# A change to a kernel

A Trainium2 kernel in raw Bass. Each change is traced through the code before it is run; then its result is given, and at the end why.

## The inputs

From the reference program:

~~~python
D_MODEL = 1024
BATCH = 1
SEQ = 256
DEPTH = 2
DEC_BATCH = 8
DEC_SEQ = 16
PAST_LEN = 512
CHUNK = 64
QBLK = 128
N_MIXERS = 2
N_MLA = (DEPTH + 1) // 2
N_RET = DEPTH // 2
MLA_HEADS = D_MODEL // 128
QK_NOPE = 128
QK_ROPE = 64
V_HEAD = 128
Q_LORA = 3 * D_MODEL // 8
KV_LORA = D_MODEL // 4
MLA_SCALE = (QK_NOPE + QK_ROPE) ** -0.5
RET_HEADS = 4
RET_DK = D_MODEL // RET_HEADS
RET_DV = 2 * D_MODEL // RET_HEADS
FFN_DIM = 256 * ((8 * D_MODEL // 3 + 255) // 256)
EPS = 1e-6
ROPE_THETA = 10000.0
kernel_name = 'mla_retention_macaron_stream_step'
_drawn_inputs = setup_inputs
def setup_inputs(seed: int = 0) -> dict:
    key = jax.random.key(seed)
    ks = iter(jax.random.split(key, 40))
    D, F = D_MODEL, FFN_DIM
    def nrm(shape, scale=1.0):
        return jax.random.normal(next(ks), shape, jnp.float32) * scale
    def gain(shape):
        return 1.0 + 0.01 * jax.random.normal(next(ks), shape, jnp.float32)
    return {
        'x_prompt': nrm((BATCH, SEQ, D)),
        'x_sample': nrm((DEC_BATCH, DEC_SEQ, D)),
        'cache_ckv': nrm((N_MLA, DEC_BATCH, PAST_LEN, KV_LORA)),
        'cache_kpe': nrm((N_MLA, DEC_BATCH, PAST_LEN, QK_ROPE)),
        'state_ret': nrm((N_RET, DEC_BATCH, RET_HEADS, RET_DK, RET_DV)),
        'norm_ffn1': gain((DEPTH, D)),
        'w_ffn1_gate': nrm((DEPTH, D, F), D ** -0.5),
        'w_ffn1_up': nrm((DEPTH, D, F), D ** -0.5),
        'w_ffn1_down': nrm((DEPTH, F, D), F ** -0.5),
        'norm_mix': gain((DEPTH, D)),
        'w_dq': nrm((N_MLA, D, Q_LORA), D ** -0.5),
        'q_norm': gain((N_MLA, Q_LORA)),
        'w_uq': nrm((N_MLA, Q_LORA, MLA_HEADS * (QK_NOPE + QK_ROPE)), Q_LORA ** -0.5),
        'w_dkv': nrm((N_MLA, D, KV_LORA + QK_ROPE), D ** -0.5),
        'kv_norm': gain((N_MLA, KV_LORA)),
        'w_uk': nrm((N_MLA, KV_LORA, MLA_HEADS, QK_NOPE), KV_LORA ** -0.5),
        'w_uv': nrm((N_MLA, KV_LORA, MLA_HEADS, V_HEAD), KV_LORA ** -0.5),
        'w_o_mla': nrm((N_MLA, MLA_HEADS * V_HEAD, D), (MLA_HEADS * V_HEAD) ** -0.5),
        'w_ret_in': nrm((N_RET, D, 2 * RET_HEADS * RET_DK + 2 * RET_HEADS * RET_DV), D ** -0.5),
        'ret_gn': gain((N_RET, RET_HEADS * RET_DV)),
        'w_ret_out': nrm((N_RET, RET_HEADS * RET_DV, D), (RET_HEADS * RET_DV) ** -0.5),
        'norm_ffn2': gain((DEPTH, D)),
        'w_ffn2_gate': nrm((DEPTH, D, F), D ** -0.5),
        'w_ffn2_up': nrm((DEPTH, D, F), D ** -0.5),
        'w_ffn2_down': nrm((DEPTH, F, D), F ** -0.5),
        'norm_final': gain((D,)),
    }
def setup_inputs(seed=0):
    import zlib
    import numpy as np
    out = dict(_drawn_inputs(seed))
    spreads = {}
    factors = {'norm_ffn1': 6.905,
     'norm_mix': 3.635,
     'q_norm': 8.0,
     'kv_norm': 5.83,
     'ret_gn': 64.0,
     'norm_ffn2': 21.911,
     'norm_final': 31.365}
    for name, (base, spread) in spreads.items():
        noise = np.random.default_rng([zlib.crc32(name.encode()), seed]).standard_normal(out[name].shape)
        drawn = base * np.exp(spread * noise) if base else spread * noise
        out[name] = jnp.asarray(drawn.astype(out[name].dtype))
    for name, factor in factors.items():
        out[name] = (out[name] * factor).astype(out[name].dtype)
    return out
~~~

## The kernel

This version passes the check below. Parts that the changes do not touch are left out, as marked.

~~~python
from contextlib import ExitStack
import concourse.bass as bass
import numpy as np
from concourse import mybir
from concourse.alu_op_type import AluOpType as ALU
F32 = mybir.dt.float32
F32R = mybir.dt.float32r
ACT = mybir.ActivationFunctionType
AX = mybir.AxisListType
P = 128
D_MODEL, SEQ, DEPTH, DEC_BATCH, DEC_SEQ, PAST_LEN = 1024, 256, 2, 8, 16, 512
CHUNK, QBLK = 64, 128
MLA_HEADS, NOPE, ROPE, Q_LORA, KV_LORA = D_MODEL // 128, 128, 64, 3 * D_MODEL // 8, D_MODEL // 4
MLA_SCALE = (NOPE + ROPE) ** -0.5
RET_HEADS = 4
RET_DK, RET_DV = D_MODEL // RET_HEADS, 2 * D_MODEL // RET_HEADS
FFN_DIM = 256 * ((8 * D_MODEL // 3 + 255) // 256)
EPS = 1e-6
ROPE_THETA = 10000.0
T = SEQ + DEC_BATCH * DEC_SEQ
TT = T // P
KD = D_MODEL // P
KF = FFN_DIM // P
KQ = Q_LORA // P
KV = KV_LORA // P
SLOT = 2 * KD * P
UQ = 2 * (NOPE + ROPE)
HALF = KF // 2
GAINS = [("norm_ffn1", 0), ("norm_mix", 0), ("norm_ffn2", 0), ("norm_ffn1", 1), ("norm_mix", 1), ("norm_ffn2", 1),
         ("norm_final", None), ("q_norm", 0), ("kv_norm", 0), ("ret_gn", 0)]
FINAL_GAIN = 3 * DEPTH * KD
# ... lines 32 to 38 stand in the diff
def stream_kernel(nc, a, out):
    ctx = ExitStack()
    with ctx:
        def sb(name, shape, dt=F32, where=ctx):
            return where.enter_context(nc.sbuf_tensor(name, shape, dt))
        def tile(t, i, n=T):
            flat = t[:, :, :].rearrange("p k n -> p (k n)")
            return flat[:, i * n:(i + 1) * n] if isinstance(i, int) else flat[:, bass.ds(i * n, n)]
        def gain(i):
            return gains[:, i:i + 1] if isinstance(i, int) else gains[:, bass.ds(i, 1)]
        sems = {}
        def sem(name):
# ... lines 51 to 63 stand in the diff
        rsb = sb("rsb", [P, T + TT])
        var = sb("var", [P, T])
# ... lines 66 to 72 stand in the diff
        gate_ps, up_ps, down_ps, norm_ps, misc_ps = bank[0:2], bank[2:4], bank[4:6], bank[6], bank[7]
        with ExitStack() as r:
            AH = sb("AH", [P, KF, T], F32R, r)
            AL = sb("AL", [P, KF, T], F32R, r)
            gs = sb("gs", [P, 2, T], F32, r)
            si = sb("si", [P, 2, T], F32, r)
            au = sb("au", [P, 2, T], F32, r)
            Y = sb("Y", [P, KD, T], F32, r)
            ys = sb("ys", [P, 4, 4], F32, r)
            offset_x2 = sb("offset_x2", [P, 48], F32, r)
            X2H = sb("X2H", [P, KD, T], F32R, r)
            X2L = sb("X2L", [P, KD, T], F32R, r)
        y_rows = Y[:, :, :].rearrange("p k n -> p (k n)").rearrange("p (t n) -> p t n", t=TT)
        y_acc = ((down_ps[0], down_ps[1]), (norm_ps, misc_ps), (gate_ps[0], up_ps[0]))
        y_squares = [x[:, :, :].rearrange("p e n -> p (e n)")[:, 0:HN] for x in (gs, si)]
        raw_in = [sem("raw_in0"), sem("raw_in1")]
        hi_done, lo_done, multiplied = sem("hi_done"), sem("lo_done"), sem("multiplied")
        def load(sp, c, s, pieces):
            if not (isinstance(c, int) and c < 2):
                sp.wait_ge(lo_done, c - 1)
            for (lo, hi), src in pieces:
                dst = RAW[:, s, lo:hi].rearrange("p (k n) -> p k n", n=src.shape[2])
                sp.dma_start(dst, src).then_inc(raw_in[s], 16)
# ... lines 96 to 102 left out
        def split_hi(act, c, s, turn, width):
# ... lines 104 to 106 left out
            for dst, src in cuts(s, width):
                ins = act.activation(dst(WH), src, ACT.Copy)
            ins.then_inc(hi_done, 1)
        def split_lo(dve, c, s, width):
            dve.wait_ge(hi_done, c + 1)
            for dst, src in cuts(s, width):
                ins = dve.tensor_tensor(dst(WL), src, dst(WH).bitcast(F32), ALU.subtract)
# ... lines 114 to 134 left out
        def norm_tile_act(act, s, m, g, base=0, xh=XH):
            act.wait_ge(sem(f"x_ready{s}"), m + (base + 1))
            act.activation(tile(xh, m), tile(X, m), ACT.Copy, scale=g).then_inc(sem("xh"), 1)
        def norm_tile_dve(dve, s, m, g, xh=XH, xl=XL):
            dve.wait_ge(sem("xh"), m + (KD * s + 1))
            dve.scalar_tensor_tensor(tile(xl, m), tile(X, m), g, tile(xh, m).bitcast(F32),
                                     ALU.mult, ALU.subtract).then_inc(sem("xl"), 1)
        def norm_sums_pool(pool, s, base=0, tiles=KD):
            pool.wait_ge(sem(f"x_ready{s}"), base + 1)
            pool.tensor_tensor(acc[:, :], X[:, 0, :], X[:, 0, :], ALU.mult).then_inc(sem("acc"), 1)
            with pool.Fori(1, tiles) as m:
                pool.wait_ge(sem(f"x_ready{s}"), m + (base + 1))
                pool.wait_ge(sem("acc"), m + KD * s)
                pool.tensor_tensor(sq[:, 0, :], tile(X, m), tile(X, m), ALU.mult).then_inc(sem("sq"), 1)
                pool.wait_ge(sem("sq"), m + (KD - 1) * s)
                pool.tensor_tensor(acc[:, :], acc[:, :], sq[:, 0, :], ALU.add).then_inc(sem("acc"), 1)
        def square_act(act, s, m):
            if m >= 3:
                act.wait_ge(sem("acc"), KD * s + m - 1)
            act.activation(sq[:, m % 2, :] if m else acc[:, :], X[:, m, :], ACT.Square).then_inc(sem("sq" if m else "acc"), 1)
# ... lines 155 to 168 left out
            pe.wait_ge(sem("acc_lo"), s + 1)
            ps = sum_bank(s)
            pe.matmul(ps[:, 0:T], ones_r[:, :], acch[:, :], start=True, stop=False)
            pe.matmul(ps[:, 0:T], ones_r[:, :], accl[:, :], start=False, stop=True).then_inc(sem("sum_done"), 1)
        def norm_root_act(act, s):
            act.wait_ge(sem("eps_set"), 1)
            act.wait_ge(sem("sum_done"), s + 1)
            act.activation(var[:, :], sum_bank(s)[:, 0:T], ACT.Sqrt, bias=root_y[:, 3:4], scale=1.0 / D_MODEL)\
                .then_inc(sem("root_done"), 1)
        def norm_root_dve(dve, s):
            dve.wait_ge(sem("root_done"), s + 1)
            dve.reciprocal(rsb[:, 0:T], var[:, :]).then_inc(sem("rs"), 1)
        KS = KD // 2
        ON_ACT = 1
        def piece(W, k):
            return W[:, k // KS, (k % KS) * 4 * P:(k % KS + 1) * 4 * P]
        def is_last(k):
            return k % KS == KS - 1
# ... lines 187 to 193 stand in the diff
                if k >= ON_ACT:
                    load_frames(sp, k)
                if is_last(k):
                    for c in (0, 1):
                        sp.dma_start(piece(RAW, k)[:, c * 2 * P:(c + 1) * 2 * P], a["w_first"][:, k, c * 2 * P:(c + 1) * 2 * P])\
                          .then_inc(raw_in[s], 16)
                else:
                    sp.dma_start(piece(RAW, k), a["w_first"][:, k, :]).then_inc(sem(f"x_in{k}" if k else "piece_in"), 16)
# ... lines 202 to 208 stand in the diff
            act.activation(piece(WH, k), piece(RAW, k), ACT.Copy).then_inc(hi_done if is_last(k) else sem("piece_hi"), 1)
        def piece_lo(dve, k):
            dve.wait_ge(*((hi_done, k // KS + 1) if is_last(k) else (sem("piece_hi"), pieces_before(k) + 1)))
# ... lines 212 to 218 stand in the diff
                act.activation(Y[:, k, :] if k else acc[:, :], X[:, k, :], ACT.Square).then_inc(sem("sq" if k else "acc"), 1)
            for k in range(KD):
                piece_hi(act, k)
                if k == 0:
                    continue
                if k == 1:
                    act.wait_ge(sem("xh"), 1)
                if is_last(k):
                    act.wait_ge(sem(f"x_in{k}"), 16)
                act.activation(XH[:, k, :], X[:, k, :], ACT.Copy, scale=gain(k)).then_inc(sem("xh"), 1)
            for k in range(KS):
                square(k)
            split_hi(act, 2, 0, 1, SLOT)
            for k in range(KS, KD):
                square(k)
            sum_hi_act(act, 0)
            split_hi(act, 3, 1, 1, SLOT)
            norm_root_act(act, 0)
        def start_pool(pool):
            pool.memset(ones, 1.0).then_inc(sem("ones_set"), 1)
            pool.memset(root_y[:, 3:4], EPS).then_inc(sem("eps_set"), 1)
        def start_dve(dve):
            def add(k):
# ... lines 242 to 248 stand in the diff
                piece_lo(dve, k)
                norm_tile_dve(dve, 0, k, gain(k))
            for k in range(1, KS):
                add(k)
            split_lo(dve, 2, 0, SLOT)
            for k in range(KS, KD):
                add(k)
            sum_lo_dve(dve, 0)
            split_lo(dve, 3, 1, SLOT)
            norm_root_dve(dve, 0)
        N_DOWN = KF // 2
        class Ffn:
            def __init__(self, f, li, which, s, c0, next_widths, xh=XH, xl=XL, banks_free=0, root_later=False):
                self.root_later = root_later
                self.xh, self.xl, self.banks_free = xh, xl, banks_free
                self.f, self.s, self.c0, self.c1 = f, s, c0, c0 + KF
                self.first, self.last = c0 == 0, s + 1 == N_NORMS - 1
                self.down_width = SLOT if self.last else HALF * P
                self.a_scale = 0.5 if self.last else 1.0
                self.first_banks = ((down_ps[0], down_ps[1]), (norm_ps, misc_ps)) if self.first else tuple(zip(gate_ps, up_ps))
                self.wg = a[f"w_ffn{which}_gate"][li].rearrange("(k p) n -> p k n", p=P)
                self.wu = a[f"w_ffn{which}_up"][li].rearrange("(k p) n -> p k n", p=P)
                self.wd = a[f"w_ffn{which}_down"][li].rearrange("(k p) n -> p k n", p=P)
# ... lines 272 to 305 left out
            def pe_start(self, pe):
                for k in range(KD):
                    s, last = k // KS, k == KD - 1
                    for n, (W, x) in enumerate(((WH, XH), (WL, XH), (WH, XL))):
# ... lines 310 to 316 left out
                        for j, banks in enumerate(self.first_banks):
                            for part, ps in enumerate(banks):
# ... lines 319 to 325 left out
            def pe(self, pe):
                def gate_pair(i, first):
                    unused = self.first and isinstance(i, int) and i == 1
                    for j in (0, 1):
                        s = (self.c0 + j) % 2
                        pe.wait_ge(lo_done, self.c0 + j + 2 * i + 1)
                        for part, ps in ((0, gate_ps[j]), (1, up_ps[j])):
                            if unused and j == 1 and part == 0:
                                pe.wait_ge(sem("root_done"), 1)
# ... lines 335 to 339 left out
                            if first and j == 0 and part == 0:
                                for tiles in (range(KD - 2), range(KD - 2, KD)):
                                    for k in tiles:
                                        pe.wait_ge(sem("xh"), KD * self.s + k + 1)
                                        pe.matmul(ps[:, 0:T], w(WH, k), self.xh[:, k, :], start=(k == 0), stop=False)
                                    for k in tiles:
                                        pe.matmul(ps[:, 0:T], w(WL, k), self.xh[:, k, :], start=False, stop=False)
                                    if self.last and tiles[0]:
                                        self.turn_frames(pe, 0, 0)
                                    for k in tiles:
# ... lines 350 to 366 left out
                def down_pair(i, first):
                    for mm_ in (0, 1):
                        for j in (0, 1):
# ... lines 370 to 375 left out
                            for k in range(HALF):
# ... lines 377 to 379 left out
                                mm = product(pe, down_ps[mm_][:, 0:T], w, k, AH[:, kk, :], AL[:, kk, :],
# ... lines 381 to 388 left out
            def turn_frames(self, pe, t, half):
                for k in range(HN // P):
                    pe.matmul(y_acc[t][half][:, k * P:(k + 1) * P], X[:, half * (HN // P) + k, t * P:(t + 1) * P], ident[:, :],
# ... lines 392 to 477 left out
            def dve(self, dve):
# ... lines 479 to 534 left out
                def down_pair(i, widths):
                    for q in (0, 1):
                        m = 2 * i + q
                        c = down(m, widths[q])
                        dve.scalar_tensor_tensor(tile(X, m), down_ps[q][:, 0:T], 0.5, tile(X, m), ALU.mult, ALU.add)\
# ... lines 540 to 604 left out
        KT = KV * (PAST_LEN + DEC_SEQ)
        MASK_ROW = (ROPE, ROPE + 32)
        with ExitStack() as r:
            mtab = sb("mtab", [P, 2 * T], F32, r)
            mcos, msin = mtab[:, 0:T], mtab[:, T:2 * T]
            shared = sb("shared", [P, MLA_HEADS * T + KV * D_MODEL], F32, r)
            qn = shared[:, 0:MLA_HEADS * T].rearrange("p (h n) -> p h n", h=MLA_HEADS)
            wuk = shared[:, MLA_HEADS * T:].rearrange("p (k n) -> p k n", k=KV)
            ps_ = shared[:, 0:2 * (PAST_LEN + P)].rearrange("p (s n) -> p s n", s=2)
            qp = sb("qp", [P, MLA_HEADS, T], F32, r)
            kall = sb("kall", [P, KV + 1, T], F32, r)
            ckvT, kpT = kall[:, 0:KV, :], kall[:, KV, :]
            tok = sb("tok", [P, KV_LORA], F32, r)
            kt = sb("kt", [P, 2, KT + KW], F32, r)
            ktc = kt[:, :, 0:KT].rearrange("p s (t n) -> p s t n", t=KV)
            ktp = kt[:, :, KT:KT + KW]
            wuv = sb("wuv", [P, KV, D_MODEL], F32, r)
            wukT = sb("wukT", [P, MLA_HEADS, KV_LORA], F32, r)
            qps = sb("qps", [P, 2, DEC_BATCH, MLA_HEADS, DEC_SEQ], F32, r)
            lat = sb("lat", [P, KV, DEC_BATCH, MLA_HEADS, DEC_SEQ], F32, r)
            with ExitStack() as r1:
# ... lines 626 to 633 left out
                ckv = sb("ckv", [P, KV, T], F32, r1)
# ... lines 635 to 649 left out
        class Mla:
# ... lines 651 to 658 left out
            def look_dve(self, dve, q):
                if self.widths[q + 2]:
                    split_lo(dve, self.c0 + q + 2, (self.c0 + q) % 2, self.widths[q + 2])
            def sp(self, sp):
# ... lines 663 to 673 left out
                sp.dma_start(wuv[:, :, :], a["w_uv"][0].rearrange("(k p) h n -> p k (h n)", p=P)).then_inc(sem("wuv_in"), 16)
# ... lines 675 to 690 left out
            def sp_attention(self, sp):
                sp.wait_ge(multiplied, self.c0 + 7)
                sp.wait_ge(sem("m_ckvT"), KV)
# ... lines 694 to 698 left out
                for b in range(2, DEC_BATCH + 1):
                    if b < DEC_BATCH:
# ... lines 701 to 705 left out
                    if b > NCB:
                        sp.wait_ge(sem("m_olat"), b - NCB)
                        sp.dma_start(cc[:, (b - 1) % NCB, :, :], a["ckv"][b - 1]).then_inc(sem(f"cc_in{(b - 1) % NCB}"), 16)
            def pe(self, pe):
                c0 = self.c0
                def projection(q, k_tiles, xh, xl, at, ready, inside=None, at_k=0):
# ... lines 712 to 714 left out
                    for part, ps in enumerate(banks):
# ... lines 716 to 734 left out
                for g in range(4):
                    q, s = 3 + g, (c0 + 3 + g) % 2
                    pe.wait_ge(lo_done, c0 + q + 1)
                    for part in range(3):
                        ps = (gate_ps, up_ps, down_ps)[part][q % 2]
# ... lines 740 to 755 left out
                for g in range(KD // 2):
# ... lines 757 to 761 left out
                    for part, ps in enumerate((gate_ps[g % 2], up_ps[g % 2])):
# ... lines 763 to 775 left out
            def pe_prompt(self, pe):
                pe.wait_ge(sem("ident_in"), 16)
                pe.wait_ge(sem("wuv_in"), 16)
                def values(i):
# ... lines 780 to 782 left out
                    for t in range(KV):
                        pe.wait_ge(sem("m_ckvT"), t + 1)
                        mm = pe.matmul(self.VAL_BANKS[i][:, 0:512], ckvT[:, t, kt_ * P:(kt_ + 1) * P],
                                       wuv[:, t, half * 512:(half + 1) * 512], start=(t == 0), stop=(t == KV - 1))
                    mm.then_inc(sem("m_val"), 1)
                def new_rows():
                    pe.wait_ge(sem("m_prT"), MLA_HEADS)
                    for k in range(KV):
                        mm = pe.transpose(down_ps[1][:, k * P:(k + 1) * P], ckvT[:, k, SEQ:T], ident[:, :])
                    mm.then_inc(sem("m_tok_turned"), 1)
                def keys(h):
# ... lines 794 to 799 left out
                    for t in range(KV):
                        mm = pe.matmul(gate_ps[1 - h % 2][:, 0:SEQ], wuk[:, t, h * P:(h + 1) * P], ckvT[:, t, 0:SEQ],
                                       start=(t == 0), stop=(t == KV - 1))
# ... lines 803 to 819 left out
                def turn(h):
# ... lines 821 to 825 left out
                    for i in range(SC // P):
                        mm = pe.transpose(down_ps[h % 2][:, i * P:(i + 1) * P], pr[:, h % 2, i * P:(i + 1) * P], ident[:, :])
# ... lines 828 to 842 left out
                def sample_queries(i):
# ... lines 844 to 847 left out
                    if i >= 2:
                        pe.wait_ge(sem("m_lat"), KV * (i - 1))
                    for t in range(KV):
# ... lines 851 to 880 left out
            VAL_BANKS = (norm_ps, misc_ps, down_ps[1], down_ps[0])
            SA, SB, MIX = up_ps, (down_ps[0], norm_ps), (down_ps[1], misc_ps)
            LAST_MIX = (misc_ps, norm_ps)
            def sample_scores(self, pe, b):
                pe.wait_ge(sem(f"kt_in{b % 2}"), 32 * (b // 2 + 1))
                pe.wait_ge(sem("m_kt_new"), 2 * (b + 1))
                if b == 0:
                    pe.wait_ge(sem("m_qps"), 3)
                    pe.wait_ge(sem("m_lat"), 4 * KV)
# ... lines 890 to 895 left out
                qs = [x.rearrange("p h q -> p (h q)") for x in (lat[:, 0, b, :, :], lat[:, 1, b, :, :],
# ... lines 897 to 905 left out
            def pe_sample(self, pe):
# ... lines 907 to 914 left out
                def mix(b):
# ... lines 916 to 921 left out
                        pe.wait_ge(sem("m_ol"), MLA_HEADS)
                    if b >= 2:
                        pe.wait_ge(sem("m_olat"), b - 1)
                    for t in range(KV):
                        if b == DEC_BATCH - 1:
                            ps = self.LAST_MIX[t]
                        for k in range(NC + 1):
                            lhs = cc[:, b % NCB, k, t * P:(t + 1) * P] if k < NC else tok[:, t * P:(t + 1) * P]
                            mm = pe.matmul(ps[:, t * P:(t + 1) * P], lhs, psT[:, b % 2, k * P:(k + 1) * P],
                                           start=(k == 0), stop=(k == NC))
                        if t == KV - 1 or b == DEC_BATCH - 1:
                            mm.then_inc(sem("m_smixed"), 1)
                for b in range(DEC_BATCH):
                    turn(b)
                    if b == 1:
                        mix(0)
                    if b + 2 < DEC_BATCH:
                        self.sample_scores(pe, b + 2)
# ... lines 940 to 953 stand in the diff
                    act.wait_ge(sem("m_proj"), 6 + 3 * n)
                    if n >= 1:
                        act.wait_ge(sem("m_turn_read"), n)
                    for lo in range(0 if n else ROPE, P, ROPE):
                        mid, hi = lo + ROPE // 2, lo + ROPE
                        act.activation(pe_swap[lo:mid, :], pe_raw[mid:hi, :], ACT.Copy).then_inc(sem("m_swap"), 1)
                        act.activation(pe_swap[mid:hi, :], pe_raw[lo:mid, :], ACT.Copy).then_inc(sem("m_swap"), 1)
                for q in range(3):
                    if q == 2:
                        act.wait_ge(sem("m_acc_q"), KQ)
                        act.activation(acch[:, :], acc_q[:, :], ACT.Copy).then_inc(sem("m_sum_hi"), 1)
                        act.wait_ge(sem("m_ssq"), 1)
                        act.activation(var[:, 0:T], norm_ps[:, 0:T], ACT.Sqrt, bias=root_y[:, 3:4], scale=1.0 / Q_LORA).then_inc(sem("m_var_q"), 1)
                    self.look_act(act, q)
                    for t in ((0, 1), (2,), ())[q]:
                        act.wait_ge(sem("m_proj"), t + 1)
                        act.activation(cqh[:, t, :], cq[:, t, :], ACT.Copy, scale=gain(Q_GAIN + t)).then_inc(sem("m_cqh"), 1)
                act.wait_ge(sem("m_acc_kv"), KV)
# ... lines 972 to 988 left out
                def new_rows():
                    act.wait_ge(sem("m_tok_turned"), 1)
                    act.activation(tok[:, :], down_ps[1][:, 0:KV_LORA], ACT.Copy).then_inc(sem("m_tok"), 1)
                def sample_queries(i):
                    act.wait_ge(sem("m_qlat"), i + 1)
                    ps = gate_ps[i % 2]
                    for t in range(KV):
                        act.activation(lat[:, t, :, 2 * i:2 * i + 2, :].rearrange("p b e q -> p e b q"),
                                       ps[:, t * 2 * P:(t + 1) * 2 * P].rearrange("p (e b q) -> p e b q", e=2, b=DEC_BATCH),
# ... lines 998 to 1006 left out
                def turned(h):
# ... lines 1008 to 1012 left out
                    act.activation(prT[:, h % 2, :], down_ps[h % 2][:, 0:SC], ACT.Copy).then_inc(sem("m_prT"), 1)
# ... lines 1014 to 1057 left out
                for b in range(DEC_BATCH):
# ... lines 1059 to 1066 left out
                    for j, (dst, src) in enumerate(((slice(0, HP), sa[:, 0:HP]), (slice(HP, PAST_LEN), sb_[:, 0:HP]),
                                                    (slice(new, new + DEC_SEQ), sa[:, HP:KW]))):
                        act.activation(ps_[:, b % 2, dst], src, ACT.Exp, bias=stat[:, b % 2, 2:3], scale=MLA_SCALE,
                                       accum_out=stat[:, b % 2, 4 + j:5 + j]).then_inc(sem("m_sexp"), 1)
                turned_probs(DEC_BATCH - 2)
                turned_probs(DEC_BATCH - 1)
                for i in range(2):
                    act.wait_ge(sem("m_vout"), i + 1)
                    act.activation(XH[:, 4 * i:4 * i + 4, SEQ:T], down_ps[i][:, :].rearrange("p (h n) -> p h n", h=4),
# ... lines 1076 to 1089 left out
            def dve(self, dve):
# ... lines 1091 to 1093 left out
                for q in range(3):
# ... lines 1095 to 1104 left out
                    self.look_dve(dve, q)
# ... lines 1106 to 1121 left out
                for g in range(4):
                    q = 3 + g
                    for part in range(3):
# ... lines 1125 to 1128 left out
                        dst = qn[:, 2 * g + part, :] if part < 2 else pe_raw[:, :]
                        dve.tensor_tensor(dst, (gate_ps, up_ps, down_ps)[part][q % 2][:, 0:T], rq[:, :], ALU.mult)\
                           .then_inc(sem("m_proj"), 1)
                        if part == 0 and g == 2:
                            dve.wait_ge(sem("m_rkv"), 1)
                            for t in range(KV):
# ... lines 1135 to 1138 left out
                    if g < 2:
                        self.look_dve(dve, q)
# ... lines 1141 to 1143 left out
                self.look_dve(dve, 5)
                def mixed(b):
                    dve.wait_ge(sem("m_smixed"), b + 1)
                    dve.tensor_copy(lat[:, :, b, :, :].rearrange("p t h q -> p t (h q)"),
                                    self.MIX[b % 2][:, 0:KV * P].rearrange("p (t n) -> p t n", t=KV))\
                       .then_inc(sem("m_olat"), 1)
# ... lines 1150 to 1153 left out
                for h in range(MLA_HEADS):
# ... lines 1155 to 1158 left out
                    for blk in range(NP):
                        n = (blk + 1) * QBLK
                        dve.tensor_reduce(stat[:, h % 2, blk:blk + 1], up_ps[h % 2][:, at:at + n], AX.X, ALU.max)\
# ... lines 1162 to 1180 left out
                for b in range(DEC_BATCH):
                    st = stat[:, b % 2, :]
                    for j, (ps, n) in enumerate(((self.SA[b % 2], KW), (self.SB[b % 2], HP))):
                        dve.wait_ge(sem("m_sscores"), 2 * b + 1 + j)
                        dve.tensor_reduce(st[:, j:j + 1], ps[:, 0:n], AX.X, ALU.max).then_inc(sem("m_smax"), 1)
# ... lines 1186 to 1190 left out
                    dve.tensor_reduce(st[:, 7:8], st[:, 4:7], AX.X, ALU.add).then_inc(sem("m_sinv"), 1)
# ... lines 1192 to 1199 left out
                for b in range(DEC_BATCH - 3, DEC_BATCH - 1):
                    mixed(b)
                b = DEC_BATCH - 1
                for t in range(KV):
                    dve.wait_ge(sem("m_smixed"), DEC_BATCH + t)
                    dve.tensor_copy(lat[:, t, b, :, :].rearrange("p h q -> p (h q)"), self.LAST_MIX[t][:, t * P:(t + 1) * P])\
                       .then_inc(sem("m_olat"), 1)
                for i in range(2):
                    dve.wait_ge(sem("m_oh"), MLA_HEADS + i + 1)
                    dve.tensor_tensor(XL[:, 4 * i:4 * i + 4, SEQ:T], down_ps[i][:, :].rearrange("p (h n) -> p h n", h=4),
                                      XH[:, 4 * i:4 * i + 4, SEQ:T].bitcast(F32), ALU.subtract).then_inc(sem("m_ol"), 1)
                for g in range(KD // 2):
                    for part in range(2):
                        m = 2 * g + part
                        dve.wait_ge(*((multiplied, c0 + 7 + g + 1) if part else (sem("m_o_part0"), g + 1)))
                        dve.tensor_tensor(X[:, m, :], X[:, m, :], (gate_ps, up_ps)[part][g % 2][:, 0:T], ALU.add)\
                           .then_inc(sem(f"x_ready{self.s + 1}"), 1)
                        if part and g < KD // 2 - 1:
                            self.look_dve(dve, 7 + g)
# ... lines 1219 to 1224 left out
                self.look_dve(dve, 6 + KD // 2)
                sum_lo_dve(dve, self.s + 1)
                norm_root_dve(dve, self.s + 1)
            def pool(self, pool):
# ... lines 1229 to 1239 left out
                for name, src, n, total, ready in (("q", cq, KQ, acc_q, 0), ("kv", ckv, KV, acc_kv, KQ)):
                    for t in range(n):
# ... lines 1242 to 1244 left out
                        dst = sq[:, 0, :] if t else total[:, :]
                        pool.tensor_tensor(dst, src[:, t, :], src[:, t, :], ALU.mult)\
# ... lines 1247 to 1250 left out
                for n in range(5):
# ... lines 1252 to 1260 left out
                    for lo, dst in outs:
                        pool.tensor_tensor(dst, pe_cos[lo:lo + ROPE, :], pe_sin[lo:lo + ROPE, :], ALU.add)\
                            .then_inc(sem("m_rope"), 1 if len(outs) == 2 else 2)
                pool.wait_ge(sem("m_rope"), 3 + 3 * 4)
                sample = qp[:, :, SEQ:T].rearrange("p h (b q) -> p b h q", b=DEC_BATCH)
# ... lines 1266 to 1269 left out
                for b in range(DEC_BATCH):
# ... lines 1271 to 1282 left out
        HV, E, D = RET_DV, RET_DV // P, RET_DK // P
        PAIR = 2 * DEC_SEQ
        PAIRS = DEC_BATCH // 2
        N_NEW = D * (DEC_BATCH + 1)
# ... lines 1287 to 1289 left out
        with ExitStack() as r:
# ... lines 1291 to 1305 left out
            qz = sb("qz", [P, D, DEC_BATCH * PAIR], F32, r)
            st = sb("st", [P, DEC_BATCH, D, HV], F32, r)
# ... lines 1308 to 1318 left out
        class Retention:
# ... lines 1320 to 1324 left out
            def __init__(self, s, c0, next_ffn):
# ... lines 1326 to 1328 left out
                self.x_base = 1 + KD * (RET_HEADS - 1)
# ... lines 1330 to 1341 left out
            def look_dve(self, dve, h, q):
                split_lo(dve, self.c0 + q + 2 + self.PER * h, (self.c0 + q) % 2, SLOT)
            def sp(self, sp):
# ... lines 1345 to 1349 left out
                k0, v0 = RET_HEADS * RET_DK, 2 * RET_HEADS * RET_DK
                g0 = v0 + RET_HEADS * HV
# ... lines 1352 to 1371 left out
                def pair_values(h):
                    sp.wait_ge(sem("r_v"), (TT + 1) * h + 1)
                    for odd in range(2):
                        for j in range(PAIRS):
                            src = vf[j * PAIR + odd * DEC_SEQ:j * PAIR + (odd + 1) * DEC_SEQ, :]
                            for e in range(2):
                                row = j * PAIR + e * DEC_SEQ
                                sp.dma_start(vp[row:row + DEC_SEQ, odd, :], src).then_inc(sem("r_vd_in"), 16)
# ... lines 1380 to 1391 left out
                with sp.Fori(1, RET_HEADS) as h:
# ... lines 1393 to 1404 left out
                store_states(RET_HEADS - 1, 0)
                self.next_ffn.load_gate(sp, 0, 1)
                store_states(RET_HEADS - 1, 1)
                store_states(RET_HEADS - 1, 2)
# ... lines 1409 to 1413 left out
            def wait_stored(self, engine):
                for group in range(3):
                    engine.wait_ge(self.stored[group], self.GROUP * RET_HEADS + (16 if group == 2 else 0))
            def turned_keys(self):
                return [ps[:, at:at + RET_DK] for ps, at in zip(self.TURNED_K, (0, RET_DK, 0, RET_DK))]
            def pe(self, pe):
                self.pe_columns(pe, 0, 0, self.Q_BANKS, wait_x=True)
                norm_sum_pe(pe, self.s)
                with pe.Fori(0, RET_HEADS - 1) as h:
                    self.pe_head(pe, h)
                    self.pe_columns(pe, h + 1, 0, self.Q_BANKS)
                self.pe_head(pe, RET_HEADS - 1)
            def pe_columns(self, pe, h, q, banks, wait_x=False):
                s = (self.c0 + q) % 2
                pe.wait_ge(lo_done, self.PER * h + (self.c0 + q + 1))
                for part, ps in enumerate(banks):
                    for k in range(KD):
                        if wait_x and part == 0:
                            pe.wait_ge(sem("xl"), KD * self.s + k + 1)
                        mm = product(pe, ps[:, 0:T], lambda W, k: W[:, s, (2 * k + part) * P:(2 * k + part + 1) * P],
                                     k, XH[:, k, :], XL[:, k, :], k == 0, k == KD - 1)
                    mm.then_inc(multiplied if part else sem("r_part"), 1)
            def pe_head(self, pe, h):
                c = self.c0 + self.PER * h
                def slot(q):
                    return (self.c0 + q) % 2
# ... lines 1440 to 1445 stand in the diff
                            wh, wl = WH[:, slot(q), k * HV:(k + 1) * HV], WL[:, slot(q), k * HV:(k + 1) * HV]
                            xh, xl = (W[:, rows * j + k, t * P:(t + 1) * P] for W in (XH, XL))
                            pe.matmul(ps[:, :], xh, wh, start=(j == 0 and k == 0), stop=False)
                            pe.matmul(ps[:, :], xh, wl, start=False, stop=False)
                            mm = pe.matmul(ps[:, :], xl, wh, start=False, stop=(j == 1 and k == rows - 1))
                        if n == TT - 1:
                            mm.then_inc(multiplied, 1)
                        elif j == 1:
                            mm.then_inc(sem("r_part"), 1)
                pe.wait_ge(self.x_done, KD * h + 1)
                self.pe_columns(pe, h, 1, self.K_BANKS)
                values(0)
                values(1)
                pe.wait_ge(sem("r_T"), 4 * h + 4)
                pe.wait_ge(sem("r_qz"), 3 * D * h + 3 * D)
                for t, ps in enumerate(self.TURNED_K):
                    for d in range(D):
                        at = (t % 2 * D + d) * P
# ... lines 1464 to 1536 left out
                for d in range(D):
# ... lines 1538 to 1541 left out
                    for t in range(2):
                        for k, v in ((kh, vh), (kh, vl), (kl, vh)):
                            mm = pe.matmul(self.NEW_BANKS[4 * PAIRS + d][:, :], k[:, t, d * P:(d + 1) * P], v[:, t, :],
                                           start=(t == 0 and k is kh and v is vh), stop=(t == 1 and k is kl))
                    mm.then_inc(sem("r_new"), 1)
                for m, ps in enumerate(self.OUT_BANKS):
# ... lines 1548 to 1562 left out
            def act(self, act):
# ... lines 1564 to 1567 left out
                with act.Fori(1, RET_HEADS - 1) as h:
                    self.act_head(act, h)
                    self.look_act(act, h, self.PER - 1)
                self.act_head(act, RET_HEADS - 1, True)
                for m in range(KD):
                    if m == 3:
                        self.look_act(act, RET_HEADS - 1, 6)
# ... lines 1575 to 1578 left out
                self.look_act(act, RET_HEADS - 1, self.PER - 1)
# ... lines 1580 to 1582 left out
            def act_head(self, act, h, last=False, first=False):
# ... lines 1584 to 1587 left out
                def value_tiles():
                    for n, t in enumerate(self.V_ORDER):
# ... lines 1590 to 1607 left out
                for i, src in enumerate(self.turned_keys()):
                    z = ZETA + (i if i < 2 else 3)
                    act.activation(kh[:, i, :], src, ACT.Copy, scale=hc[:, z:z + 1]).then_inc(sem("r_kh"), 1)
# ... lines 1611 to 1615 left out
                act.wait_ge(sem("r_o"), h + 1)
                for t in range(TT):
                    act.activation(on[:, t, :], self.O_BANKS[t][:, :], ACT.Square, accum_out=rst[:, 0, t:t + 1]).then_inc(sem("r_sq"), 1)
                act.wait_ge(sem("r_var"), 2 * h + 2)
                act.activation(rst[:, 2, 0:TT], rst[:, 1, 0:TT], ACT.Sqrt).then_inc(sem("r_root"), 1)
                act.wait_ge(sem("r_root"), h + 1)
                for t in range(TT):
                    act.activation(on[:, t, :], self.O_BANKS[t][:, :], ACT.Copy, scale=rst[:, 2, t:t + 1]).then_inc(sem("r_on"), 1)
                silu(0)
                silu(1)
                self.look_act(act, h, 4)
                silu(2)
                z_hi(0)
                z_hi(1)
                silu(3)
                z_hi(2)
                z_hi(3)
                self.look_act(act, h, 5)
# ... lines 1634 to 1641 stand in the diff
                    ins = dve.tensor_tensor(rturn[:, i, :], rturn[:, i, :], rsb[:, 0:T], ALU.mult)
                    ins.then_inc(sem("r_rturn"), 1)
                dve.wait_ge(sem("r_rturn"), 2)
                self.dve_head(dve, 0, first=True)
                self.look_dve(dve, 0, self.PER - 1)
                with dve.Fori(1, RET_HEADS - 1) as h:
                    self.dve_head(dve, h)
                    self.look_dve(dve, h, self.PER - 1)
                self.dve_head(dve, RET_HEADS - 1, True)
                for m in (KD - 2, KD - 1):
                    norm_tile_dve(dve, self.s + 1, m, gain(KD * (self.s + 1) + m))
                self.look_dve(dve, RET_HEADS - 1, self.PER - 1)
                sum_lo_dve(dve, self.s + 1)
                self.wait_stored(dve)
                norm_root_dve(dve, self.s + 1)
            def token_columns(self, dve):
                tokens = [x.rearrange("p (t n) -> p t n", t=TT) for x in (sq[:, 0, :], rsb[:, 0:T])]
                dve.tensor_tensor(tokens[0], tokens[1], ident[:, :].unsqueeze(1).broadcast_to([P, TT, P]), ALU.mult)\
                   .then_inc(sem("r_rturn"), 1)
                dve.wait_ge(sem("r_rturn"), 3)
                dve.tensor_reduce(rsb[:, T:T + TT], tokens[0], AX.X, ALU.add).then_inc(sem("r_rturn"), 1)
            def dve_head(self, dve, h, last=False, first=False):
                c = self.c0 + self.PER * h
                cos, sin = rturn[:, 0, :], rturn[:, 1, :]
                for i in range(2):
                    dve.wait_ge(sem("r_part"), self.PARTS * h + (i + 1))
                    if i:
                        if first:
                            self.token_columns(dve)
                            self.look_dve(dve, h, 1)
# ... lines 1672 to 1678 left out
                    if not first:
                        self.look_dve(dve, h, i)
                self.look_dve(dve, h, 2)
                for n, t in enumerate(self.V_ORDER):
# ... lines 1683 to 1689 left out
                for i, src in enumerate(self.turned_keys()):
                    dve.wait_ge(sem("r_kh"), 4 * h + (2, 4)[i // 2])
                    z = ZETA + min(i, 2)
                    dve.scalar_tensor_tensor(kl[:, i, :], src, hc[:, z:z + 1], kh[:, i, :].bitcast(F32),
# ... lines 1694 to 1696 left out
                self.look_dve(dve, h, 3)
# ... lines 1698 to 1719 left out
                def z(e):
# ... lines 1721 to 1724 left out
                    dve.scalar_tensor_tensor(zf[:, e % 2, :], self.TURNED_O[e][:, 0:T], gain(E * h + (RET_GAIN + e)),
# ... lines 1726 to 1729 left out
                self.look_dve(dve, h, 4)
# ... lines 1731 to 1747 left out
                self.look_dve(dve, h, 5)
                for m, ps in enumerate(self.OUT_BANKS):
# ... lines 1750 to 1753 left out
                    dve.tensor_tensor(X[:, m, :], X[:, m, :], ps[:, 0:T], ALU.add).then_inc(self.x_done, 1)
                    if m == 3:
                        self.look_dve(dve, h, 6)
# ... lines 1757 to 1761 left out
            def pool(self, pool):
# ... lines 1763 to 1766 left out
                with pool.Fori(0, RET_HEADS) as h:
                    for i, dst in enumerate((qT, kT)):
                        pool.wait_ge(sem("r_rot"), 8 * h + (4 * i + 4))
                        pool.tensor_tensor(dst[:, 0, :], rot4[:, 0, :], rot4[:, 2, :], ALU.subtract).then_inc(sem("r_T"), 1)
                        pool.tensor_tensor(dst[:, 1, :], rot4[:, 1, :], rot4[:, 3, :], ALU.add).then_inc(sem("r_T"), 1)
# ... lines 1772 to 1779 left out
                        else:
# ... lines 1781 to 1783 left out
                            for d, op in enumerate((ALU.subtract, ALU.add)):
# ... lines 1785 to 1790 left out
        c_last = c_ret + Retention.PER * RET_HEADS
        whole, half = (SLOT, SLOT), (0, 0)
        last_ffn = Ffn(3, 1, 2, 5, c_last, half, banks_free=KD * RET_HEADS)
# ... lines 1794 to 1797 left out
        def _(sp):
# ... lines 1799 to 1807 left out
        def _(pool):
# ... lines 1809 to 1812 left out
        def _(act):
# ... lines 1814 to 1818 left out
        def _(dve):
# ... lines 1820 to 1824 left out
        def _(pe):
# ... lines 1826 to 1828 left out
def constants():
    f = np.float32
    pos = np.concatenate([np.arange(SEQ), np.tile(PAST_LEN + np.arange(DEC_SEQ), DEC_BATCH)]).astype(f)
    def angles(d):
        inv = f(1.0) / (f(ROPE_THETA) ** (np.arange(0, d, 2, dtype=f) / f(d)))
        ang = (inv[:, None] * pos[None, :]).astype(f).astype(np.float64)
        return np.cos(ang).astype(f), np.sin(ang).astype(f)
    cos, sin = angles(ROPE)
    mla = np.concatenate([np.tile(cos, (4, 1)), np.tile(np.concatenate([-sin, sin]), (2, 1))], axis=1)
    lg = np.log(f(1.0) - f(2.0) ** (-5.0 - np.arange(RET_HEADS, dtype=f))).astype(f).astype(np.float64)
    scale = RET_DK ** -0.5
    p, i = np.arange(P)[:, None], np.arange(SEQ)[None, :]
    s, j = p % DEC_SEQ, np.arange(P)[None, :]
    heads = []
    for g in lg:
        prompt = np.where(i >= p, np.exp(g * np.maximum(i - p, 0)), 0.0) * scale
        mine = (p // DEC_SEQ == j // DEC_SEQ) & (j % DEC_SEQ >= s)
        sample = np.where(mine, np.exp(g * np.maximum(j % DEC_SEQ - s, 0)), 0.0) * scale
        xi = np.broadcast_to(np.exp(g * (j % DEC_SEQ + 1)), (P, P))
        z = np.exp(g * (DEC_SEQ - 1 - s)) * scale
        low = p // DEC_SEQ % 2 == 1
        zeta = [np.exp(g * (SEQ - 1 - p)) * scale, np.exp(g * (SEQ - 1 - P - p)) * scale, z, z * low,
                np.full((P, 1), np.exp(g * DEC_SEQ)), np.zeros((P, 3))]
        heads.append(np.concatenate([prompt, prompt[:, 0:P], sample, xi] + zeta, axis=1))
    return {"c_ident": np.eye(P, dtype=f), "c_mla": mla, "c_rtab": np.concatenate(angles(RET_DK), axis=1),
            "c_ret": np.concatenate(heads, axis=1).astype(f)}
INPUTS = ["state_ret", "w_ffn1_gate", "w_ffn1_up", "w_ffn1_down", "w_dq", "w_uq", "w_dkv",
          "w_uk", "w_uv", "w_o_mla", "w_ret_in", "w_ret_out", "w_ffn2_gate", "w_ffn2_up", "w_ffn2_down"]
OUTPUTS = [("y", (T, D_MODEL)),
           ("new_ckv", (P, KV, T)), ("new_kpe", (ROPE, T)),
           ("new_state_prompt", (1, 1, RET_HEADS, RET_DK, RET_DV)),
           ("new_state_sample", (1, DEC_BATCH, RET_HEADS, RET_DK, RET_DV))]
def rows_on_partitions(x):
    return x.reshape(-1, P).T
def tiles_first(x):
    return x.T.reshape(x.shape[1] // P, P, x.shape[0]).transpose(1, 0, 2)
def kernel(**inputs):
    import concourse.bacc as bacc
    from concourse.bass_utils import run_bass_kernel_spmd
# ... lines 1868 to 1876 stand in the diff
        first.reshape(2, KD, P, 2, P).transpose(2, 1, 3, 0, 4).reshape(P, KD, 4 * P))
    half = PAST_LEN // 2
    arrays["ckv_dram"] = np.ascontiguousarray(ckv.reshape(DEC_BATCH, PAST_LEN // P, P, KV_LORA).transpose(0, 2, 1, 3))
    turned = ckv.transpose(0, 2, 1).reshape(DEC_BATCH, KV, P, PAST_LEN).transpose(0, 2, 1, 3)
    arrays["ckvT_dram"] = np.ascontiguousarray(np.concatenate([turned[..., half:], turned[..., :half]], axis=3))
    arrays["kpeT_dram"] = np.ascontiguousarray(np.concatenate([kpe[:, :half].transpose(0, 2, 1), kpe[:, half:].transpose(0, 2, 1)], axis=1))
    arrays["g_rows_dram"] = np.ascontiguousarray(np.broadcast_to(np.asarray(inputs["norm_final"]).reshape(1, D_MODEL), (P, D_MODEL)))
    arrays["w_ukT_dram"] = np.ascontiguousarray(np.asarray(inputs["w_uk"])[0].transpose(2, 1, 0))
    arrays.update({f"{n}_dram": x for n, x in constants().items()})
    a = {n[:-5]: nc.dram_tensor(n, x.shape, mybir.dt.from_np(x.dtype), kind="ExternalInput").ap()
         for n, x in arrays.items()}
    out = {n: nc.dram_tensor(f"{n}_dram", shape, F32, kind="ExternalOutput").ap() for n, shape in OUTPUTS}
    stream_kernel(nc, a, out)
    r = run_bass_kernel_spmd(nc, [arrays], core_ids=[0]).results[0]
    y = r["y_dram"]
    new_ckv = r["new_ckv_dram"].transpose(2, 1, 0).reshape(T, KV_LORA)
    new_kpe = r["new_kpe_dram"].T
    return (y[:SEQ].reshape(1, SEQ, D_MODEL), y[SEQ:].reshape(DEC_BATCH, DEC_SEQ, D_MODEL),
            new_ckv[:SEQ].reshape(1, 1, SEQ, KV_LORA), new_kpe[:SEQ].reshape(1, 1, SEQ, ROPE), r["new_state_prompt_dram"],
            new_ckv[SEQ:].reshape(1, DEC_BATCH, DEC_SEQ, KV_LORA), new_kpe[SEQ:].reshape(1, DEC_BATCH, DEC_SEQ, ROPE),
            r["new_state_sample_dram"])
~~~

## The check

Each version is built for the chip and then run in the instruction-level simulator with its race detector on. The run must end, and the outputs must be finite and agree with the reference within bounds. A version can fail by a data race, a semaphore race, a deadlock, NaN or inf, wrong values, a read of memory that it has not written, or a refusal by the build. The simulator fills memory that was never written with NaN and refuses most reads of bytes that still belong to an earlier tile.

## Change 1, to the kernel above

~~~diff
--- before.py
+++ after.py
@@ -32,7 +32,7 @@
 Q_GAIN = FINAL_GAIN + KD
 KV_GAIN = Q_GAIN + KQ
 RET_GAIN = KV_GAIN + KV
-NG = RET_GAIN + RET_HEADS * RET_DV // P
+NG = RET_GAIN + RET_HEADS * RET_DV // P + 3
 N_NORMS = 3 * DEPTH + 1
 STORES = 2 + TT + 1
 HN = D_MODEL // 2
@@ -51,13 +51,14 @@
             if name not in sems:
                 sems[name] = ctx.enter_context(nc.semaphore(name))
             return sems[name]
-        X = sb("X", [P, KD, T])
         XH = sb("XH", [P, KD, T], F32R)
         XL = sb("XL", [P, KD, T], F32R)
         RAW = sb("RAW", [P, 2, SLOT])
         WH = sb("WH", [P, 2, SLOT], F32R)
         WL = sb("WL", [P, 2, SLOT], F32R)
-        gains = sb("gains", [P, NG])
+        gains_x = sb("gains_x", [P, NG + KD * T])
+        gains = gains_x[:, 0:NG]
+        X = gains_x[:, NG:].rearrange("p (k n) -> p k n", k=KD)
         ident = sb("ident", [P, P])
         ones_r = sb("ones", [P, P], F32R)
         ones = ones_r[:, :].bitcast(F32)
@@ -66,7 +67,7 @@
         sq = sb("sq", [P, 2, T])
         acc = sb("acc", [P, T])
         root_y = sb("root_y", [P, 4])
-        offset_tiles = sb("offset_tiles", [P, 32])
+        offset_tiles = sb("offset_tiles", [P, 29])
         acch = sb("acch", [P, T], F32R)
         accl = sb("accl", [P, T], F32R)
         bank = [ctx.enter_context(nc.psum_tensor(f"bank{i}", [P, 512], F32)) for i in range(8)]
@@ -187,7 +188,8 @@
         def pieces_before(k):
             return k - k // KS
         def load_frames(engine, k):
-            engine.dma_start(X[:, k, :], a["x"][:, k, :]).then_inc(sem(f"x_in{k}"), 16)
+            dst, src = (X[:, k, :], a["x"][:, k - 1, :]) if k else (gains_x[:, 0:NG + T], a["gains_x"])
+            engine.dma_start(dst, src).then_inc(sem(f"x_in{k}"), 16)
         def start_sp(sp):
             for k in range(KD):
                 s = k // KS
@@ -202,7 +204,7 @@
             sp.dma_start(ident[:, :], a["c_ident"]).then_inc(sem("ident_in"), 16)
         def start_pe(pe):
             pe.wait_ge(sem("ones_set"), 1)
-            for _ in range(8):
+            for _ in range(10):
                 pe.matmul(misc_ps[:, 0:P], ones[:, :], ones[:, :], start=True, stop=True)
         def piece_hi(act, k):
             act.wait_ge(*((raw_in[k // KS], 32) if is_last(k) else (sem(f"x_in{k}"), 32) if k else (sem("piece_in"), 16)))
@@ -212,7 +214,6 @@
             dve.tensor_tensor(piece(WL, k), piece(RAW, k), piece(WH, k).bitcast(F32), ALU.subtract)\
                .then_inc(lo_done if is_last(k) else sem("piece_lo"), 1)
         def start_act(act):
-            act.dma_start(gains[:, :], a["gains"]).then_inc(sem("gains_in"), 16)
             for k in range(ON_ACT):
                 load_frames(act, k)
             def square(k):
@@ -242,7 +243,6 @@
                 dve.wait_ge(sem("sq"), k)
                 dve.wait_ge(sem("acc"), k)
                 dve.tensor_tensor(acc[:, :], acc[:, :], Y[:, k, :], ALU.add).then_inc(sem("acc"), 1)
-            dve.wait_ge(sem("gains_in"), 16)
             dve.wait_ge(sem("x_in0"), 16)
             dve.tensor_scalar(XH[:, 0, :], X[:, 0, :], gain(0), None, ALU.mult).then_inc(sem("xh"), 1)
             for k in range(KD):
@@ -940,14 +940,17 @@
                     if b > 1:
                         mix(b - 1)
                 mix(DEC_BATCH - 1)
-                for i, ps in enumerate(down_ps):
-                    for e in range(4):
-                        h = 4 * i + e
+                def value_out(h, t):
+                    return pe.matmul(down_ps[h // 4][:, h % 4 * P:(h % 4 + 1) * P], wuv[:, t, h * P:(h + 1) * P], lat[:, t, :, h, :],
+                                     start=(t == 0), stop=(t == KV - 1))
+                for t in range(KV):
+                    pe.wait_ge(sem("m_olat"), DEC_BATCH + t)
+                    for h in (0, 4):
+                        value_out(h, t)
+                for i in range(2):
+                    for h in range(4 * i + 1, 4 * i + 4):
                         for t in range(KV):
-                            if h == 0:
-                                pe.wait_ge(sem("m_olat"), DEC_BATCH + t)
-                            mm = pe.matmul(ps[:, e * P:(e + 1) * P], wuv[:, t, h * P:(h + 1) * P], lat[:, t, :, h, :],
-                                           start=(t == 0), stop=(t == KV - 1))
+                            mm = value_out(h, t)
                     mm.then_inc(sem("m_vout"), 1)
             def act(self, act):
                 def swap(n):
@@ -1440,6 +1443,7 @@
                 def values(j):
                     q, rows = 2 + j, KD // 2
                     pe.wait_ge(lo_done, c + (q + 1))
+                    pe.wait_ge(sem("root_done"), self.s + 1)
                     for n, t in enumerate(self.V_ORDER):
                         ps = self.V_BANKS[t]
                         for k in range(rows):
@@ -1634,8 +1638,8 @@
                 if not last:
                     self.look_act(act, h, 6)
             def dve(self, dve):
+                self.look_dve(dve, 0, 0)
                 norm_root_dve(dve, self.s)
-                self.look_dve(dve, 0, 0)
                 dve.wait_ge(sem("rs"), self.s + 1)
                 dve.wait_ge(self.stored[2], 16)
                 for i in range(2):
@@ -1868,9 +1872,11 @@
     nc = bacc.Bacc("TRN2", target_bir_lowering=False, num_devices=1)
     arrays = {f"{n}_dram": np.ascontiguousarray(inputs[n]) for n in INPUTS}
     frames = np.concatenate([np.asarray(inputs["x_prompt"])[0], np.asarray(inputs["x_sample"]).reshape(-1, D_MODEL)])
-    arrays["x_dram"] = np.ascontiguousarray(tiles_first(frames))
-    arrays["gains_dram"] = np.ascontiguousarray(np.concatenate(
-        [rows_on_partitions(np.asarray(inputs[n])[li] if li is not None else np.asarray(inputs[n])) for n, li in GAINS], axis=1))
+    tiles = tiles_first(frames)
+    arrays["x_dram"] = np.ascontiguousarray(tiles[:, 1:, :])
+    arrays["gains_x_dram"] = np.ascontiguousarray(np.concatenate(
+        [rows_on_partitions(np.asarray(inputs[n])[li] if li is not None else np.asarray(inputs[n])) for n, li in GAINS]
+        + [np.zeros((P, 3), np.float32), tiles[:, 0, :]], axis=1))
     ckv, kpe = np.asarray(inputs["cache_ckv"])[0], np.asarray(inputs["cache_kpe"])[0]
     first = np.stack([np.asarray(inputs[f"w_ffn1_{n}"])[0][:, :2 * P] for n in ("gate", "up")])
     arrays["w_first_dram"] = np.ascontiguousarray(
~~~

### Trace

1. The diff in order.
 - `NG` grows by 3.
 - `X` and `gains` become views of one buffer, `gains_x`.
 - `offset_tiles` goes from 32 to 29 columns.
 - `load_frames(0)` fetches gains and tile 0 in one DMA that increments `x_in0`.
 - `start_pe` runs 10 warm-up matmuls into `misc_ps`.
 - The `gains_in` DMA and its DVE wait go.
 - The last `wuv` products are reordered over `down_ps[0]` and `down_ps[1]`, with waits on `m_olat`.
 - Retention's `values` gains a `root_done` wait.
 - Retention's DVE swaps `look_dve(0, 0)` with `norm_root_dve`.
 - The host arrays `x` and `gains_x` are rebuilt.

2. Widths. The norms give 7*8 = 56 columns, `q_norm` 3, `kv_norm` 2 and `ret_gn` 2048/128 = 16, so 77 in all. `NG` is now 80. `gains_x` is 80 + 8*384 = 3152 columns. The DMA writes `gains_x[:, 0:NG + T]`, which is 464 columns. The host concatenates 77 + 3 + 384 = 464. The shapes agree. The key `gains_x_dram` loses five characters and becomes `gains_x`. All parts are float32.

3. Space. Gains grow by 3 columns and `offset_tiles` shrinks by 3, so the sum stays the same. If tensors are padded to 32 bytes, 77 columns (308 bytes) already took 320 and 29 columns (116) still take 128. No growth follows.

4. Are the views legal where handles stood before? `gains_x[:, NG:].rearrange("p (k n) -> p k n", k=KD)` splits a contiguous free run; `tile` then merges it back with steps 384 and 1. The partition dimension is still dim 0 with one row as its step, as the Trainium skill requires on its SBUF page. `tile` already applied `bass.ds` to a view (`flat`), and `gain` now does the same. Start byte 320 within the row is a multiple of 4. Tile m occupies columns 80+384m to 464+384m; for m = 7 it ends at 3152, inside the buffer.

5. Are all frame tiles written under the new indices? For k = 0 the ACT queue writes `X[:, 0, :]` through columns 80 to 463. For k = 1 SP reads `a["x"][:, 0, :]`, which the host cut from `tiles[:, 1:, :]`, so it is tile 1. For k = 7 the index is 6, the last of seven. Correct. The three zero columns 77 to 79 are written and are above every gain index (`RET_GAIN` 61 plus at most 15 is 76).

6. Who orders the gain reads now that `gains_in` is gone? DVE does `dve.wait_ge(sem("x_in0"), 16)` before `gain(0)`. One DMA alone increments `x_in0`, because piece 0 increments `piece_in`; 16 therefore means all the data landed. ACT's first gain read is at k = 1, after `act.wait_ge(sem("xh"), 1)`, which follows DVE's instruction and so the DMA. ACT's `square(0)` reads `X[:, 0, :]` after that same wait. `piece_hi(k)` for k = 1, 2 waits for `x_in{k}` at 32 (frame 16 plus piece 16), and for k = 3 the explicit wait for 16 stands. Every later gain reader follows this start. Closed.

7. Warm-up matmuls. The two extra ones write `misc_ps[:, 0:P]` with `start=True, stop=True`, after `ones_set`, on the same engine as the first real use of that bank. MATMULs complete in program order, and a real group starts over. Nothing else counts them. Closed.

8. Value output, first trip. At t = 0 the wait is `m_olat` >= 8. DVE's increments are `mixed(0)` to `mixed(6)`, seven, then the eighth for b = 7, t = 0, and the ninth for t = 1. So at 8 `lat[:, 0]` is complete for all samples, and products h = 0 and h = 4 may read it. At t = 1 the wait is 9, so `lat[:, 1]` is complete.

9. Does h = 4 write `down_ps[1]` too early? Formerly it ran after `m_olat` reached 9; now after 8. `MIX[0]` is `down_ps[1]`; its last use is b = 6, read by `mixed(6)`, the seventh increment. Sample 7 uses `LAST_MIX`, that is `misc_ps` and `norm_ps`. DVE's pending ninth copy therefore reads `norm_ps`, a different bank. `down_ps[0]` is opened after the same wait of 8 as before. No conflict.

10. Do open groups clear each other? The groups of h = 0 and h = 4 are open together, but in different banks; the skill's PSUM page says `first_mm` clears only the bank it writes. Both stop at t = 1 before h = 1 starts in `down_ps[0]` and h = 5 in `down_ps[1]`. Later starts clear bits, not data, so columns 0 to 127 stay. Columns for h = 1, 2, 3 are 128 to 511, and likewise h = 5 to 7.

11. Signals. `mm` is h = 3, t = 1, then h = 7, t = 1, giving `m_vout` 1 and 2. At 1, h = 0 has completed too, by PE order. ACT then reads `down_ps[0]` while PE writes only `down_ps[1]`. At 2 that bank is finished. Closed.

12. The Retention swap. `look_dve(0, 0)` splits chunk c0+2 into `WL`. Formerly this came after DVE's wait on `root_done`, so `lo_done` >= c0+3 told PE that ACT's Sqrt had read the sum bank. Now it does not. Could `values(0)` overwrite the sum bank before that read? The added `pe.wait_ge(sem("root_done"), self.s + 1)` replaces the order: `root_done` is incremented by the Sqrt itself. The earlier `pe_columns(h, 1, ...)` waits only for `lo_done` c0+2, a chunk whose split is not moved, so its ordering is unchanged.

13. Can the new wait never be met? `root_done` rises once per norm; for s = 4 it must reach 5. Sqrt needs `sum_done` 5, from `norm_sum_pe(pe, self.s)`, which PE issues before the first `pe_head`. So PE does not wait on its own later work. In the loop over heads the constant 5 is already met, and only a later norm raises the count further.

14. Can DVE block now? `split_lo` waits for `hi_done` c0+3, from ACT's split of chunk c0+2. That needs raw data and PE's first columns, whose `xl` and `lo_done` come from earlier DVE work. ACT's opening lines in Retention are left out; the printed `norm_root_act` waits only for `eps_set` and `sum_done`, neither of which needs the moved reciprocal. A cycle would require ACT to wait on `rs` or the rotation before its split, which no printed line shows.

15. Is `WL` free at the earlier split? Its slot held chunk c0, used by `pe_columns(0, 0)`. The waits at the head of `split_hi` are left out. Formerly the reciprocal's wait on `root_done` also ordered it: that needs `sum_done`, and PE reaches that after those same columns. The split now rests on `hi_done` alone: the visible pattern in `look_dve` is one wait, `hi_done`, per slot reuse. SP's next `RAW` load, guarded by `lo_done`, simply comes earlier.

16. Weighing. Data layout, counts and bank order all close. The riskiest new access is Retention's value matmul over the sum bank, closed by the new `root_done` wait; next is the early write of `down_ps[1]` by h = 4, closed by `m_olat` >= 8. The residual risk sits in ACT's unseen opening order and `split_hi` waits. The forecast is a pass.

Verdict before the run: it passes the check (chance of passing: 87 in 100).

### Result

The version passed the check.

## Why change 1 passed

A near version failed with a data race:

~~~text
PsumBankConflict: PSUM bank conflict (core 0): PE WRITE(bank6) and the earlier Activation READ(bank6) both use PSUM bank 6, partitions 0-31, and nothing orders them: the earlier instruction is Activation instruction #458 and engine PE is only synchronized with Activation instructions through #457.
Prior Instruction I-1923 : ACT Activation wait:S[sum_done]>=5 out=[dt.float32@var_set:[[384, 128], [1, 384]]] in=[dt.float32@bank6_set:[[512, 128], [1, 384]], dt.float32@root_y_set+3:[[4, 128], [1, 1]], 0.0009765625, 0] func=ActivationFunctionType.Sqrt  update:S[root_done]++1
[cut]
~~~

From that version to this one:

~~~diff
--- before.py
+++ after.py
@@ -1444,4 +1444,5 @@
                     q, rows = 2 + j, KD // 2
                     pe.wait_ge(lo_done, c + (q + 1))
+                    pe.wait_ge(sem("root_done"), self.s + 1)
                     for n, t in enumerate(self.V_ORDER):
                         ps = self.V_BANKS[t]
~~~

The place most likely to break is the swap in Retention's `dve`. `look_dve(0, 0)` now runs before `norm_root_dve(dve, self.s)`.

In the kernel before this change, DVE first waited on `root_done`. Its split of chunk c0+2 then raised `lo_done` to c0+3, the value `values(0)` waits for. That wait therefore carried the end of ACT's Sqrt to PE. After the swap `lo_done` says nothing about the Sqrt.

The near version had the swap without `pe.wait_ge(sem("root_done"), self.s + 1)`. Its message names ACT's Sqrt I-1923, which waits for `sum_done` >= 5, reads bank6 (`norm_ps`) and increments `root_done`. PE writes bank6 while synchronized with ACT only through #457, one instruction short of #458. The PE write is not printed, so that it is the first value matmul is likely; `V_BANKS` and `sum_bank` are left out.

The added line makes PE wait for 5, with `s` = 4, on the increment attached to the Sqrt itself. It cannot deadlock on PE's account, since `norm_sum_pe` precedes `pe_head`.

The deciding rule is in the message and in the Trainium skill's PSUM page: two engines may not touch one bank and quadrant at once, so software must order them.

On a chip. No chip run of this version is shown, and a pass in the simulator leaves that open.

The trace in hindsight. The forecast was right. Step 12 decided it: it saw that `lo_done` no longer carries the Sqrt and that the new `root_done` wait does, the pair the near message points to. Step 13 recounts to 5 for `s` = 4, matching `sum_done` >= 5 in the message. The sums 77, 80, 464 and 3152 hold, as do `m_olat` 8 and 9.

Steps 14 and 15 rested on left-out lines, ACT's opening order and `split_hi`'s waits; the pass settles in the simulator that neither gave a deadlock or a race. Step 8's seven increments include `mixed` calls in left-out lines, and step 12 took the bank overlap from unprinted bank lists.

To carry over. When a DVE split is moved ahead of a wait on another engine's result, check whether a third engine relied on the split's semaphore for that result, and give it a direct wait on the PSUM reader's own increment.
